# A change to a kernel

A Trainium2 kernel in raw Bass. Each change is traced through the code before it is run; then its result is given, and at the end why.

## The inputs

From the reference program:

~~~python
D_MODEL = 1024
BATCH = 1
SEQ = 256
DEPTH = 2
N_A_LAYERS = DEPTH // 2
N_B_LAYERS = DEPTH - N_A_LAYERS
CONV_WIDTH = 3
FFN_HIDDEN = -(-8 * D_MODEL // (3 * 256)) * 256
N_HEADS = 16
N_KV_GROUPS = 4
HEADS_PER_GROUP = N_HEADS // N_KV_GROUPS
HEAD_DIM = 64
L_CMP = 32
D_CMP = 16
L_SLC = 64
N_SEL = 16
WINDOW = 512
CMP_HIDDEN = 256
Q_BLOCK = 64
N_KV_SETS = 6
RMS_EPS = 1e-5
NEG_INF = -1e30
FORCE_BONUS = 1e4
DEPTH_2 = 1
ATTN_WIDTH = D_MODEL // 2
ATTN_HEAD_DIM = 64
N_ATTN_HEADS = ATTN_WIDTH // ATTN_HEAD_DIM
MLSTM_WIDTH = D_MODEL - ATTN_WIDTH
N_MLSTM_HEADS = 4
MLSTM_HEAD_DIM = MLSTM_WIDTH // N_MLSTM_HEADS
MLSTM_CHUNK = 64
CONV_WIDTH_2 = 4
DILATED_PATTERNS = ((128, 1), (512, 4), (2048, 16))
ATTN_BLOCK = 128
ATTN_SCALE = ATTN_HEAD_DIM ** -0.5
D_FF = ((8 * D_MODEL // 3 + 255) // 256) * 256
N_MOD = 6
RMS_EPS_2 = 1e-6
IN_COLS = sum(IN_SPLITS)
_drawn_inputs = setup_inputs
def setup_inputs(seed=0):
    out = dict(first_inputs(seed))
    for name, value in second_inputs(seed + 1).items():
        if name != "x":
            out[name + "_2"] = value
    return out
def setup_inputs(seed=0):
    import zlib
    import numpy as np
    out = dict(_drawn_inputs(seed))
    spreads = {}
    factors = {'kv_norm': 7.14,
     'cmp_pe_k': 8.0,
     'cmp_pe_v': 8.0,
     'b_norm': 8.0,
     'f_norm': 2.959,
     'g_mix_2': 4.337,
     'b_conv_2': 64.0,
     'b_igate_2': 200.0,
     'q_norm_g_2': 8.0,
     'k_norm_g_2': 8.0,
     'mlstm_norm_g_2': 19.65,
     'g_ffn_2': 4.078}
    for name, (base, spread) in spreads.items():
        noise = np.random.default_rng([zlib.crc32(name.encode()), seed]).standard_normal(out[name].shape)
        drawn = base * np.exp(spread * noise) if base else spread * noise
        out[name] = __import__('jax').numpy.asarray(drawn.astype(out[name].dtype))
    for name, factor in factors.items():
        out[name] = (out[name] * factor).astype(out[name].dtype)
    return out
~~~

## The kernel

This version passes the check below. Parts that the changes do not touch are left out, as marked.

~~~python
from contextlib import ExitStack
import concourse.bass as bass
from concourse import mybir
F32 = mybir.dt.float32
F32R = mybir.dt.float32r
ALU = mybir.AluOpType
ACT = mybir.ActivationFunctionType
AX_X = mybir.AxisListType.X
P = 128
T = 256
TT = T // P
D = 1024
KT = D // P
FFN = 2816
FT = FFN // P
NH, NG = 16, 4
HD = 64
NH2 = 8
NM = 4
NEG = -1e30
SLOPES = [2.0 ** (-8.0 * (h + 1) / NH) for h in range(NH)]
# ... lines 22 to 64 left out
def layer_kernel(nc, t, out, last_stage=7):
    ctx = ExitStack()
    def sb(name, shape, dt=F32, on=ctx):
        return on.enter_context(nc.sbuf_tensor(name, shape, dt))
    def sem(name):
        return ctx.enter_context(nc.semaphore(name))
# ... lines 71 to 74 left out
    opa_hi = sb("opa_hi", [P, KT, T], F32R)
    opa_lo = sb("opa_lo", [P, KT, T], F32R)
# ... lines 77 to 81 left out
    ident = sb("ident", [P, P])
# ... lines 83 to 91 left out
    qg_hi = sb("qg_hi", [P, KT, 48], F32R)
    qg_lo = sb("qg_lo", [P, KT, 48], F32R)
    if_raw = sb("if_raw", [P, KT, 8])
    if_hi = sb("if_hi", [P, KT, 8], F32R)
# ... lines 96 to 104 stand in the diff
    dil_count = sb("dil_count", [P, 384])
    dil_mask = sb("dil_mask", [P, 384])
    lstm_mask = sb("lstm_mask", [P, 384])
    sel4 = sb("sel4", [NM, NM, P])
    small = sb("small", [P, 64])
    cfac = sb("cfac", [P, TT, NH])
    over = ExitStack()
    ada_acc = sb("ada_acc", [P, 6 * D], on=over)
    ada_raw = sb("ada_raw", [P, 2, D], on=over)
    over.close()
    over = ExitStack()
    qk_a = sb("qk_a", [P, KT, T], on=over)
    v_a = sb("v_a", [P, TT, 512], on=over)
    qk_m = sb("qk_m", [P, KT, T], on=over)
    v_m = sb("v_m", [P, TT, 512], on=over)
    og_s = sb("og_s", [P, NM, T], on=over)
    a_col = sb("a_col", [P, TT, NM], on=over)
    comb = sb("comb", [16, 2, T], on=over)
    sb("pad_a", [P, 8192 - 7168 - 8 - 512], on=over)
    ctx.push(over)
    over_b = ExitStack()
    opb_hi = sb("opb_hi", [P, KT, T], F32R, on=over_b)
    opb_lo = sb("opb_lo", [P, KT, T], F32R, on=over_b)
    d_raw = sb("d_raw", [P, 2, 2, D], on=over_b)
    d_hi = sb("d_hi", [P, 2, D], F32R, on=over_b)
# ... lines 130 to 142 stand in the diff
    kc_blk = sb("kc_blk", [P, NG, 2, 16], on=over_b)
    w2_k = sb("w2_k", [P, 2, 2, HD], on=over_b)
    w2_v = sb("w2_v", [P, 2, HD], on=over_b)
    over_b.close()
    over_b = ExitStack()
    e_dil = sb("e_dil", [P, 3, 384], on=over_b)
    pt_dil = sb("pt_dil", [P, 2, 384], on=over_b)
    rows = sb("rows", [NM, 7, T], on=over_b)
    ones_row = sb("ones_row", [NM, T], on=over_b)
    decay = sb("decay", [P, NM, 384], on=over_b)
    l_abs = sb("l_abs", [P, NM, T], on=over_b)
    l_emt = sb("l_emt", [P, NM, T], on=over_b)
    l_sq = sb("l_sq", [P, NM, T], on=over_b)
    mix = sb("mix", [P, KT, T], on=over_b)
    over_b.close()
    over_b = ExitStack()
# ... lines 159 to 161 left out
    ps = ctx.enter_context(nc.psum_tensor("ps", [P, 8, 512], F32))
# ... lines 163 to 174 left out
    opa_hi_made, opa_made = sem("opa_hi_made"), sem("opa_made")
# ... lines 176 to 190 left out
    kc_done, kc_made = sem("kc_done"), sem("kc_made")
    gate_done, gate_exp, gate_turned, gates_made = (sem("gate_done"), sem("gate_exp"), sem("gate_turned"),
                                                    sem("gates_made"))
    cs_done, cs_shift, cs_exp, cs_made = sem("cs_done"), sem("cs_shift"), sem("cs_exp"), sem("cs_made")
# ... lines 195 to 201 stand in the diff
    og_made = sem("og_made")
    if_done, if_in, if_abs = sem("if_done"), sem("if_in"), sem("if_abs")
    rows_made, a_turned, a_made = sem("rows_made"), sem("a_turned"), sem("a_made")
    m_cast, arg_made, decay_made, emt_made = (sem("m_cast"), sem("arg_made"), sem("decay_made"),
# ... lines 206 to 217 left out
    def pair(bank, n=T):
# ... lines 219 to 240 left out
    q_t = ybuf
    r_next = gu[:, 0, 0, :]
    r_sq = gu[:, 0, 1, :]
    pct = gu[:, 0, :, :]
# ... lines 245 to 256 stand in the diff
    B_FILL = {"b": 4, "n3": 12}
    def piece_ready(eng, n, j):
        if n == 0:
            eng.wait_ge(xres_made, 4)
# ... lines 261 to 295 left out
    def load_params(eng, part):
        loads = []
        for name, n in (("a_norm", 8), ("kv_norm", 8), ("b_norm", 8), ("f_norm", 16), ("final_norm", 8),
                        ("g_mix_2", 8), ("g_ffn_2", 8), ("c_2", 8), ("a_conv", 24), ("w_conv_2", 32),
                        ("b_conv_2", 8), ("b_ada_2", 48), ("mlstm_norm_g_2", 4)):
            src = t[name]
            if len(src.shape) == 3:
                src = src.rearrange("a j (k p) -> (a j k) p", p=P)
            elif len(src.shape) == 2:
                src = src.rearrange("a (k p) -> (a k) p", p=P)
            else:
                src = src.rearrange("(k p) -> k p", p=P)
# ... lines 308 to 317 left out
        for dst, src in loads[part::2]:
            eng.dma_start(dst, src).then_inc(par_loaded, 16)
    block = ctx.enter_context(nc.Block())
    @block.sync
    def _(sp):
# ... lines 323 to 342 left out
        def load_d(f, c, slot):
            src = down_weight(f).rearrange("(c j p) n -> p c j n", j=2, p=P)
            sp.dma_start(d_raw[:, slot:slot + 1, :, :], src[:, bass.ds(c, 1), :, :]).then_inc(d_loaded[slot], 16)
# ... lines 346 to 388 left out
    def _(pool):
# ... lines 390 to 409 left out
        for a, lo, w in ((1, 0, 256), (0, 256, 128)):
# ... lines 411 to 421 left out
        for h in range(NH - 1, -1, -1):
            last = pool.tensor_scalar(cmp_bias[:, :, h, :], cd, SLOPES[h], None, ALU.mult)
# ... lines 424 to 433 left out
        for lo, w in ((0, 256), (256, 128)):
# ... lines 435 to 444 left out
        for m in range(6 * KT):
# ... lines 446 to 450 left out
            else:
# ... lines 452 to 454 left out
                ins = pool.tensor_tensor(acc, acc, raw, ALU.add)
# ... lines 456 to 486 left out
    def _(act):
# ... lines 488 to 527 left out
        def split_d(dslot, slot, loaded, free, j):
# ... lines 529 to 531 left out
            act.activation(d_hi[:, dslot, :], d_raw[:, slot, j, :], ACT.Copy).then_inc(d_hi_made, 1)
        def ffn(f):
            g0, d0, c0, dc0 = FFNS[f], FT * f, CHUNK_OF[FFNS[f]], FT // 2 * f
            def step(i, r, tail=False, first=False):
# ... lines 536 to 546 left out
                act.activation(hid_hi[:, r % 2, :], gu[:, r % 2, 1, :], ACT.Copy).then_inc(hid_hi_made, 1)
                if tail:
                    split_g(g0 + 20 + r + 2)
                else:
# ... lines 551 to 553 left out
                    act.activation(part_view(g_hi, g0 + r, True), raw_cols(c % 2, r % 2, True),
                                   ACT.Copy).then_inc(g_hi_made, 1)
# ... lines 556 to 589 left out
        act.activation(qg_hi[:, :, :], qg_raw[:, :, :], ACT.Copy).then_inc(side_hi, 1)
        act.activation(if_hi[:, :, :], if_raw[:, :, :], ACT.Copy).then_inc(side_hi, 1)
        root(0)
        act.activation(csil[:, :], par_col("c_2", 0, 8), ACT.Silu).then_inc(csil_made, 1)
        for i in range(8):
# ... lines 595 to 597 left out
            act.activation(gu[:, i % 2, 0, :], ps[:, gbank(CV + i), 0:T], ACT.Copy).then_inc(c_copied, 1)
            split_g(CV + i + 2)
        for s in range(4):
            split_g(BG + s + 2)
            act.wait_ge(g_evac, BG + s + 1)
            act.activation(opb_hi[:, 2 * s:2 * s + 2, :], ybuf[:, 2 * s:2 * s + 2, :], ACT.Copy).then_inc(opb_hi_made, 1)
# ... lines 604 to 606 left out
        if last_stage >= 3:
# ... lines 608 to 614 left out
            for s in range(6):
# ... lines 616 to 619 left out
                if s < 2:
# ... lines 621 to 623 left out
                    act.activation(x[HD:P, :, 0, 0:T - 1], tiles[0:HD, :, 1:T], ACT.Copy).then_inc(kv_copied, 1)
                elif s in (2, 4):
                    k = k_dup[:, (s - 2) // 2, :, :].rearrange("p (t two) n -> p t two n", two=2)
                    act.activation(k[0:HD, :, 0, :], tiles[0:HD], ACT.Copy)
                    act.activation(k[HD:P, :, 0, :], tiles[0:HD], ACT.Copy).then_inc(kv_copied, 1)
# ... lines 629 to 635 left out
            for a in range(2):
                src = ps[:, 1, a * 64:(a + 1) * 64].rearrange("p (g n) -> p g n", g=NG)
                act.activation(vrep[:, a, :].rearrange("p (g h n) -> p g h n", g=NG, h=4),
                               src.unsqueeze(2).to_broadcast([P, NG, 4, 16]), ACT.Silu).then_inc(cmp_hid_silu, 1)
            act.wait_ge(gate_scaled, 1)
            act.activation(gate_row, gate_row, ACT.Exp, scale=-1.0).then_inc(gate_exp, 1)
            split_g(WO)
            split_g(WO + 1)
            act.wait_ge(cs_shift, 1)
# ... lines 645 to 666 stand in the diff
        if last_stage >= 5:
            for j in range(4):
                squares(4, j)
                for k in (2 * j, 2 * j + 1):
                    ins = act.activation(qk_m[:, k, :], xres[:, k, :], ACT.Square, scale=par_col("final_norm", k))
# ... lines 672 to 674 left out
            act.activation(r_next, r_next, ACT.Sqrt, bias=eps[:, 1:2]).then_inc(rms_made, 1)
            hi_of_y([(opa_hi, opa_hi_made, Y_BASE[5], 0)])
            for s in range(14):
                g = MX + s
                act.wait_ge(g_done, g + 1)
                if MX_QM <= g < MX_VM:
# ... lines 681 to 683 left out
                    act.activation(zpad[:, :, 4:T + 4], pair(gbank(g)), ACT.Copy).then_inc(z_copied, 1)
# ... lines 685 to 688 left out
                if s == 1:
# ... lines 690 to 692 left out
                    act.activation(rows[:, 5, :], rows[:, 5, :], ACT.Exp, scale=-1.0).then_inc(if_abs, 1)
                if s == 2:
                    act.wait_ge(if_abs, 2)
                    act.activation(rows[:, 5, :], rows[:, 5, :], ACT.Ln, bias=1.0).then_inc(if_abs, 1)
                if 2 <= s < 6:
                    j = s - 2
                    act.wait_ge(qk_ss, j + 1)
                    act.activation(ybuf[:, 2 * j:2 * j + 2, :], pair(j % 2), ACT.Ln, scale=1.0 / HD,
                                   bias=eps[:, 1:2]).then_inc(qk_root, 1)
                if s == 5:
                    act.wait_ge(qk_root, 4)
                    for j in range(4):
                        y = ybuf[:, 2 * j:2 * j + 2, :]
                        act.activation(y, y, ACT.Exp, scale=-0.5).then_inc(qk_root, 1)
# ... lines 707 to 712 left out
                    act.activation(og_s[:, 2 * n:2 * n + 2, :], pair(gbank(g)), ACT.Sigmoid).then_inc(og_made, 1)
        if last_stage >= 6:
            for h in range(NH2 + 4):
                if h >= 5 and h % 2 == 1:
                    j = (h - 5) // 2
                    act.wait_ge(pv_done, NH + 2 * j + 2)
# ... lines 719 to 730 stand in the diff
                act.activation(l_emt[:, m, :], ps[:, m, T:2 * T], ACT.Exp, scale=-1.0).then_inc(emt_made, 1)
                act.activation(decay[:, m, 0:256], decay[:, m, 0:256], ACT.Exp, bias=a_col[:, 0, m:m + 1])
                act.activation(decay[:, m, 256:384], decay[:, m, 256:384], ACT.Exp,
                               bias=a_col[:, 1, m:m + 1]).then_inc(decay_made, 1)
# ... lines 735 to 743 left out
            act.activation(mix[:, 0:4, :], ps[:, 0:4, 0:T], ACT.Ln, scale=1.0 / P, bias=eps[:, 1:2]).then_inc(lroot_made, 1)
            act.wait_ge(lroot_made, 1)
            for m in range(NM):
                act.activation(mix[:, m, :], mix[:, m, :], ACT.Exp, scale=-0.5).then_inc(lroot_made, 1)
            for m in range(NM):
                act.wait_ge(mix_made, m + 1)
                act.activation(opa_hi[:, 4 + m, :], mix[:, 4 + m, :], ACT.Copy).then_inc(opa_hi_made, 1)
# ... lines 751 to 760 left out
    def _(dve):
        links = [0]
        def own(ins):
            links[0] += 1
            ins.then_inc(dve_own, 1)
            dve.wait_ge(dve_own, links[0])
        def split_g(g):
# ... lines 768 to 771 left out
            dve.tensor_tensor(part_view(g_lo, g, paired), raw_step(g), part_view(g_hi, g, paired).bitcast(F32),
                              ALU.subtract).then_inc(g_lo_made, 1)
        def add_squares(n, pieces=(1, 2, 3)):
            buf = qk_m if n == 5 else ybuf
            for j in pieces:
# ... lines 777 to 780 left out
                ins = dve.tensor_tensor(buf[:, 0:2, :], buf[:, 0:2, :], buf[:, 2 * j:2 * j + 2, :], ALU.add)
# ... lines 782 to 785 left out
        def norm_parts(scale, fills):
            for hi, lo, hi_signal, hi0, lo_signal, gain, bias in fills:
# ... lines 788 to 792 left out
                for k in range(KT):
# ... lines 794 to 797 left out
                    if bias is None:
                        ins = dve.tensor_tensor(lo[:, k, :], ybuf[:, k, :], h, ALU.subtract)
                    else:
                        ins = dve.scalar_tensor_tensor(out=lo[:, k, :], in0=ybuf[:, k, :], scalar=mod_col(bias + k),
                                                       in1=h, op0=ALU.add, op1=ALU.subtract)
                    ins.then_inc(lo_signal, 1)
        def gained_lo(j, hi, lo, hi_signal, hi0, lo_signal, gain, first=0):
            for k in (2 * j, 2 * j + 1):
                dve.wait_ge(hi_signal, hi0 + k + 1)
                dve.scalar_tensor_tensor(out=lo[:, k, :], in0=xres[:, k, :], scalar=par_col(gain, first + k),
                                         in1=hi[:, k, :].bitcast(F32), op0=ALU.mult,
                                         op1=ALU.subtract).then_inc(lo_signal, 1)
# ... lines 810 to 812 left out
        def fill_a(fill, gain, bias=None):
            return (opa_hi, opa_lo, opa_hi_made, 8 * A_FILL[fill], opa_made, gain, bias)
        def split_d(dslot, slot, n, j):
            dve.wait_ge(d_hi_made, n)
            dve.tensor_tensor(d_lo[:, dslot, :], d_raw[:, slot, j, :], d_hi[:, dslot, :].bitcast(F32),
                              ALU.subtract).then_inc(d_lo_made, 1)
        def ffn(f, norm, fill=None, gain=None, bias=None):
            g0, d0, c0, dc0 = FFNS[f], FT * f, CHUNK_OF[FFNS[f]], FT // 2 * f
            def step(i, r, tail):
# ... lines 822 to 834 left out
                dve.tensor_tensor(hid_lo[:, r % 2, :], u, hid_hi[:, r % 2, :].bitcast(F32),
                                  ALU.subtract).then_inc(hid_lo_made, 1)
# ... lines 837 to 839 left out
                else:
                    c = c0 + (r + 2) // 2
                    dve.wait_ge(g_hi_made, s4 + (g0 + r + 3))
                    dve.tensor_tensor(part_view(g_lo, g0 + r, True), raw_cols(c % 2, r % 2, True),
                                      part_view(g_hi, g0 + r, True).bitcast(F32), ALU.subtract).then_inc(g_lo_made, 1)
# ... lines 845 to 871 left out
            for j in range(4):
# ... lines 873 to 876 left out
                for k in (2 * j, 2 * j + 1):
                    ins = dve.scalar_tensor_tensor(out=xres[:, k, :], in0=pair(j)[:, k % 2, :], scalar=mod_col(40 + k),
# ... lines 879 to 893 left out
        for n, (hi, lo, raw) in enumerate(((qg_hi, qg_lo, qg_raw), (if_hi, if_lo, if_raw))):
# ... lines 895 to 910 left out
        for s in range(4):
# ... lines 912 to 917 left out
            dve.tensor_tensor(opb_lo[:, 2 * s:2 * s + 2, :], y, opb_hi[:, 2 * s:2 * s + 2, :].bitcast(F32),
                              ALU.subtract).then_inc(opb_made, 1)
# ... lines 920 to 935 left out
        if last_stage >= 3:
            dve.memset(kc_blk[:, :, :, :], 0.0).then_inc(kc_zeroed, 1)
            dve.memset(x_cmp[:, :, :, 256:288], 0.0).then_inc(pad_made, 1)
            dve.memset(x_cmp[HD:P, :, :, 255:256], 0.0).then_inc(pad_made, 1)
# ... lines 940 to 945 left out
            def cmp_blocks(w):
                pe = par_col("cmp_pe_v" if w else "cmp_pe_k", 0, 16)
                for q in range(2):
                    x = x_cmp[:, w, :, 16 * q:16 * q + 256].rearrange("p g (n l two) -> p l g n two", l=8, two=2)
                    e = pe[:, 8 * q:8 * q + 8].unsqueeze(2).unsqueeze(3).to_broadcast([P, 8, NG, 16])
                    dve.tensor_tensor(b_cmp[:, 8 * q:8 * q + 8, :, :], x[:, :, :, :, 0], e, ALU.add).then_inc(b_cmp_made, 1)
            for s in range(6):
# ... lines 953 to 962 left out
                else:
# ... lines 964 to 971 left out
                    else:
                        k = k_dup[:, (s - 2) // 2, :, :].rearrange("p (t two) n -> p t two n", two=2)
                        dve.tensor_copy(k[0:HD, :, 1, :], kv[HD:P])
                        dve.tensor_copy(k[HD:P, :, 1, :], kv[HD:P]).then_inc(k_copied, 1)
# ... lines 976 to 996 left out
            dve.reciprocal(gates[:, :, :], gates[:, :, :]).then_inc(gates_made, 1)
# ... lines 998 to 1000 left out
            for b in range(2):
                dve.tensor_copy(kc_blk[HD * b:HD * b + HD, :, b, :],
                                ps[HD * b:HD * b + HD, 2, 0:64].rearrange("p (g n) -> p g n", g=NG)).then_inc(kc_made, 1)
            for half in range(2):
                v = ps[:, 2, HD * (1 + half):HD * (2 + half)].unsqueeze(1).to_broadcast([P, 8, HD])
                dve.tensor_tensor(vc_blk[:, 8 * half:8 * half + 8, :], v, blk16.unsqueeze(2).to_broadcast([P, 8, HD]),
# ... lines 1007 to 1010 left out
            own(dve.tensor_tensor(ctmp, ps[:, 4, :], cmp_bias[:, :, :, :].rearrange("p a h n -> p (a h n)"), ALU.add))
            own(dve.tensor_reduce(cmax, c4(ctmp), AX_X, ALU.max))
            dve.tensor_tensor(c4(ctmp), c4(ctmp), cmax.unsqueeze(2).to_broadcast([P, 32, 16]),
                              ALU.subtract).then_inc(cs_shift, 1)
            dve.wait_ge(cs_exp, 1)
            own(dve.tensor_reduce(cmax, c4(ctmp), AX_X, ALU.add))
            own(dve.reciprocal(cmax, cmax))
            dve.wait_ge(gates_made, 1)
            gate0 = gates[:, :, :].rearrange("p a (h b) -> p a h b", b=3)[:, :, :, 0]
            own(dve.tensor_tensor(cfac[:, :, :], cmax.rearrange("p (a h) -> p a h", a=TT), gate0, ALU.mult))
            own(dve.tensor_tensor(cfac[:, :, :], cfac[:, :, :], any_vis[:, :].unsqueeze(2).to_broadcast([P, TT, NH]),
# ... lines 1022 to 1058 stand in the diff
        if last_stage >= 5:
            add_squares(4)
            add_squares(5)
            split_g(MX + 1)
            dve.wait_ge(ss_done, 6)
            own(dve.tensor_scalar(rstd[:, :], ps[:, 0, 0:T], 1.0 / D, 1e-5, ALU.mult, ALU.add))
            own(dve.reciprocal(rstd[:, :], rstd[:, :]))
# ... lines 1066 to 1068 left out
            own(dve.reciprocal(r_next, r_next))
            own(dve.tensor_tensor(r_next, r_next, rstd[:, :], ALU.mult))
            norm_parts(r_next, [fill_a("n5", lambda k: gmod[:, k:k + 1], 0)])
            for k in range(KT):
                ins = dve.scalar_tensor_tensor(out=xres[:, k, :], in0=xres[:, k, :], scalar=par_col("final_norm", k),
# ... lines 1074 to 1078 left out
            for s in range(14):
# ... lines 1080 to 1087 left out
                elif g < MX_VM:
                    n = g - MX_QM
                    dve.wait_ge(z_copied, n + 1)
                    for a in range(2):
# ... lines 1092 to 1099 left out
                        for w in (1, 2, 3):
                            ins = dve.scalar_tensor_tensor(out=u, in0=z[:, 1 + w:T + 1 + w],
# ... lines 1102 to 1109 left out
                if s == 1:
                    dve.wait_ge(if_done, 1)
                    dve.wait_ge(side_loaded, 64)
                    for i in range(2):
                        dve.tensor_scalar(rows[:, i, :], ps[0:NM, 2, i * T:(i + 1) * T], if_bias[:, i:i + 1], None,
                                          ALU.add).then_inc(if_in, 1)
                if s < 13:
                    split_g(g + 2)
                if s == 4:
# ... lines 1119 to 1126 left out
                    dve.tensor_tensor(rows[:, 6, :], rows[:, 2, :], rows[:, 4, :], ALU.add).then_inc(rows_made, 1)
                if s == 10:
                    dve.wait_ge(a_turned, 1)
                    dve.tensor_copy(a_col[:, :, :], ps[:, 2, 0:8].rearrange("p (a n) -> p a n", a=TT)).then_inc(a_made, 1)
                if s in (10, 11):
                    for j in (2 * s - 20, 2 * s - 19):
                        dve.wait_ge(qk_root, 5 + j)
                        for k in (2 * j, 2 * j + 1):
                            ins = dve.scalar_tensor_tensor(out=qk_a[:, k, :], in0=qk_a[:, k, :],
# ... lines 1136 to 1138 left out
        if last_stage >= 6:
            for h in range(NH2 + 4):
                if 2 <= h < NH2 + 2:
                    p = h - 2
                    dve.wait_ge(exp_made, NH + p + 1)
# ... lines 1144 to 1155 stand in the diff
                    dve.wait_ge(consts, c_dil)
# ... lines 1157 to 1163 stand in the diff
                if h >= 5 and h % 2 == 1:
                    j = (h - 5) // 2
                    dve.wait_ge(opa_hi_made, 8 * A_FILL["mix"] + j + 1)
                    dve.tensor_tensor(opa_lo[:, j, :], ps[:, 6 + j % 2, 0:T], opa_hi[:, j, :].bitcast(F32),
                                      ALU.subtract).then_inc(opa_made, 1)
# ... lines 1169 to 1173 left out
            for m in range(NM):
                dve.wait_ge(m_cast, m + 1)
                dve.tensor_tensor(decay[:, m, 0:256], ps[:, m, 0:T], lstm_mask[:, 0:256], ALU.add)
                dve.tensor_tensor(decay[:, m, 256:384], ps[:, m, P:T], lstm_mask[:, 256:384], ALU.add).then_inc(arg_made, 1)
# ... lines 1178 to 1187 left out
            for m in range(NM):
# ... lines 1189 to 1193 left out
                dve.wait_ge(opa_hi_made, 8 * A_FILL["mix"] + 5 + m)
                dve.tensor_tensor(opa_lo[:, 4 + m, :], x, opa_hi[:, 4 + m, :].bitcast(F32),
                                  ALU.subtract).then_inc(opa_made, 1)
            for s in range(4):
                dve.wait_ge(g_done, MO + s + 1)
                for a in range(2):
                    k = 2 * s + a
                    ins = dve.scalar_tensor_tensor(out=xres[:, k, :], in0=pair(gbank(MO + s))[:, a, :],
# ... lines 1202 to 1217 left out
    def _(pe):
        def g_step(g, hi, lo, ready, tokens_out=False, slots=None, bank=None, waited=False):
# ... lines 1220 to 1226 left out
            for k in range(KT):
                ready(k)
                for a in range(2):
                    for n, (w, x) in enumerate(((g_hi, hi), (g_hi, lo), (g_lo, hi))):
                        wt, xt = w[:, slot, k, :], x[:, k, :]
                        st = dict(start=(k == 0 and a == 0 and n == 0), stop=(k == KT - 1 and n == 2),
                                  skip_group_check=True)
# ... lines 1234 to 1249 left out
        def filled(signal, before, per=1):
# ... lines 1251 to 1253 left out
        def sum_squares(n):
            pe.wait_ge(sq_added, n + 1)
            src, at = (qk_m, T) if n == 5 else (ybuf, 0)
# ... lines 1257 to 1259 left out
        def ffn(f, norm, hi, lo, ready):
# ... lines 1261 to 1271 left out
            def d_step(i, r, s):
# ... lines 1273 to 1277 left out
                for a in range(KT):
                    for n, (w, x) in enumerate(((d_hi, hid_hi), (d_hi, hid_lo), (d_lo, hid_hi))):
                        mm = pe.matmul(pair(a // 2)[:, a % 2, :], w[:, r % 2, a * P:(a + 1) * P], x[:, r % 2, :],
                                       start=(s == 0 and a % 2 == 0 and n == 0), stop=(s == FT - 1 and n == 2),
                                       skip_group_check=True)
# ... lines 1283 to 1309 left out
        pe.transpose(ps[:, 4, P:NROWS], prow[0:NROWS - P, 1, :], ident[0:NROWS - P, 0:NROWS - P]).then_inc(par_turned, 1)
        for s in range(8):
            g_step(CV + s, opa_hi, opa_lo, a_filled("n0") if s == 0 else no_wait)
            if s == 0:
                sum_squares(0)
        for s in range(4):
            g_step(BG + s, opa_hi, opa_lo, no_wait)
# ... lines 1317 to 1320 left out
        if last_stage >= 3:
            for s in range(6):
                g_step(KV + s, opa_hi, opa_lo, a_filled("n2") if s == 0 else no_wait, tokens_out=s in (3, 5))
# ... lines 1324 to 1358 left out
            for half in range(2):
                for a in range(2):
                    mm = pe.matmul(ps[:, 2, HD * (1 + half):HD * (2 + half)], vrep[:, a, half * P:(half + 1) * P],
# ... lines 1362 to 1364 left out
            pe.wait_ge(g_evac, evacs(QG + 3))
            for j in range(NH // 2):
                for a in range(TT):
                    at = (a * NH + 2 * j) * 16
# ... lines 1369 to 1421 stand in the diff
            ffn(1, 3, opb_hi, opb_lo, filled(opb_made, B_FILL["n3"]))
        if last_stage >= 5:
            sum_squares(4)
            sum_squares(5)
# ... lines 1426 to 1431 left out
            for s in range(14):
                g = MX + s
                g_step(g, opa_hi, opa_lo, a_filled("n5") if s == 0 else no_wait,
# ... lines 1435 to 1450 left out
                if s == 8:
                    pe.wait_ge(rows_made, 1)
                    for a in range(TT):
                        mm = pe.transpose(ps[:, 2, NM * a:NM * a + NM], rows[:, 3, a * P:(a + 1) * P], ident[0:NM, 0:NM])
                    mm.then_inc(a_turned, 1)
        if last_stage >= 6:
            pe.wait_ge(qk_made, 4)
            def dil_scores(h):
                if h >= 2:
                    pe.wait_ge(shifted, NH + h - 1)
                lo, j = HD * (h % 2), h // 2
                for a, at, w in ((1, 0, 256), (0, 256, 128)):
                    mm = pe.matmul(ps[:, h % 2, at:at + w], qk_a[lo:lo + HD, j, a * P:(a + 1) * P],
                                   qk_a[lo:lo + HD, 4 + j, 0:w], start=True, stop=True)
                mm.then_inc(scored, 1)
            for h in range(3):
                dil_scores(h)
# ... lines 1468 to 1481 stand in the diff
                o = ps[lo:lo + HD, 6 + j % 2, 0:T]
                pe.matmul(o, v_a[:, 0, h * HD:(h + 1) * HD], pt_dil[:, h % 2, 0:256], start=True, stop=False,
                          skip_group_check=True)
# ... lines 1485 to 1491 stand in the diff
                pe.wait_ge(lsq_made, m + 1)
                pe.matmul(ps[:, m, 0:T], ones[:, :], l_sq[:, m, :], start=True, stop=True).then_inc(lss_done, 1)
            pe.wait_ge(a_made, 1)
            for m in range(NM):
# ... lines 1496 to 1514 left out
            for s in range(4):
                g_step(MO + s, opa_hi, opa_lo, a_filled("mix") if s == 0 else no_wait, waited=False)
# ... lines 1517 to 1542 left out
~~~

## The check

Each version is built for the chip and then run in the instruction-level simulator with its race detector on. The run must end, and the outputs must be finite and agree with the reference within bounds. A version can fail by a data race, a semaphore race, a deadlock, NaN or inf, wrong values, a read of memory that it has not written, or a refusal by the build. The simulator fills memory that was never written with NaN and refuses most reads of bytes that still belong to an earlier tile. The race detector takes semaphore waits and drains, with what follows from them, as order. Queue order serves between TensorE's matmuls and transposes, except in the row-tile case below; on another engine it does not order a compute instruction's write after an earlier compute instruction's read, whatever the distance. It also counts as data races, when nothing orders them, two engines on one PSUM bank and 32-partition quadrant, reads included; two matmuls from different row tiles of one tiling mode into one bank and quadrant; and two Pool instructions in which different Q7 cores both read or both write the same 16 partitions, the cores being counted from each operand's start partition. A wait on an engine's compute instruction covers its earlier compute instructions. Most reads of SBUF or PSUM bytes last written under another tensor's name are refused, padding included.

## Change 1, to the kernel above

~~~diff
--- before.py
+++ after.py
@@ -96,9 +96,9 @@
     if_lo = sb("if_lo", [P, KT, 8], F32R)
     if_bias = sb("if_bias", [NM, 2])
     gates = sb("gates", [P, TT, 48])
-    nmax = sb("nmax", [P, 3, 4])
-    zsum = sb("zsum", [P, 3, 4])
-    fac = sb("fac", [P, 3, 4])
+    nmax = sb("nmax", [P, 2, 8])
+    zsum = sb("zsum", [P, 2, 8])
+    fac = sb("fac", [P, 2, 8])
     dist = sb("dist", [P, 384])
     cmp_bias = sb("cmp_bias", [P, TT, NH, 16])
     any_vis = sb("any_vis", [P, TT])
@@ -130,13 +130,18 @@
     d_lo = sb("d_lo", [P, 2, D], F32R, on=over_b)
     over_b.close()
     over_b = ExitStack()
-    e_buf = sb("e_buf", [P, 3, 768], on=over_b)
-    pt_buf = sb("pt_buf", [P, 2, 384], on=over_b)
+    e_even = sb("e_even", [P, 2, 768], on=over_b)
+    pt_buf = sb("pt_buf", [P, 2, 768], on=over_b)
     bias_h = sb("bias_h", [P, 2, 384], on=over_b)
     sb("pad_b", [P, 4096 - 3840], on=over_b)
     k_dup = sb("k_dup", [P, 2, NG, T], on=over_b)
     v_tok = sb("v_tok", [P, 2, TT, T], on=over_b)
-    x_cmp = sb("x_cmp", [P, 2, NG, 288], on=over_b)
+    over_x = ExitStack()
+    x_cmp = sb("x_cmp", [P, 2, NG, 288], on=over_x)
+    over_x.close()
+    e_odd = sb("e_odd", [P, 2, 768], on=over_b)
+    c_tmp = sb("c_tmp", [P, 2 * T], on=over_b)
+    sb("pad_x", [P, 2 * NG * 288 - 2 * 768 - 2 * T], on=over_b)
     b_cmp = sb("b_cmp", [P, 16, NG, 16], on=over_b)
     vc_blk = sb("vc_blk", [P, NH, HD], on=over_b)
     hid_cmp = sb("hid_cmp", [P, 2, 2, NG, 16], on=over_b)
@@ -195,7 +200,7 @@
     pct_done, pct_made = sem("pct_done"), sem("pct_made")
     bias_made = sem("bias_made")
     scored, shifted, exp_made, scaled = sem("scored"), sem("shifted"), sem("exp_made"), sem("scaled")
-    pt_done, pt_slc, pt_win, pv_done = sem("pt_done"), sem("pt_slc"), sem("pt_win"), sem("pv_done")
+    pt_done, pt_copied, pv_done = sem("pt_done"), sem("pt_copied"), sem("pv_done")
     comb_done = sem("comb_done")
     z_copied, conv_made = sem("z_copied"), sem("conv_made")
     qk_sq, qk_ss, qk_root, qk_made = sem("qk_sq"), sem("qk_ss"), sem("qk_root"), sem("qk_made")
@@ -245,12 +250,18 @@
     gate_row = gu[0:48, 0, 0, :]
     vrep = gu[:, 1, :, :]
     r_col = small[:, 10:12]
-    ctmp = e_buf[:, 2, 0:2 * T]
+    ctmp = c_tmp[:, :]
     blk16 = small[:, 0:8]
     cmax = small[:, 16:48]
     def kv_tiles(s):
         return gu[:, s % 4 // 2 if s >= 2 else s, :, :]
     q_gain = small[:, 8:9]
+    def e_of(h):
+        return (e_odd if h // 2 % 2 else e_even)[:, h % 2, :]
+    SOFTMAX = ((1, 0, 0, 256), (1, 1, 256, 256), (0, 0, 512, 128), (0, 1, 640, 128))
+    def pt_at(b, e, n):
+        at = (e * 2 + b) * 384 + n * P
+        return ps[:, 4 + at // 512, at % 512:at % 512 + P]
     def c4(ap):
         return ap.rearrange("p (x n) -> p x n", n=16)
     A_FILL = {"n0": 0, "n1": 1, "n2": 2, "attn": 3, "n5": 4, "mix": 5, "n6": 6}
@@ -645,22 +656,28 @@
             act.activation(ctmp, ctmp, ACT.Exp).then_inc(cs_exp, 1)
             act.wait_ge(pct_done, 1)
             act.activation(pct[:, :, :].rearrange("p a n -> p (a n)"), ps[:, 7, :], ACT.Copy).then_inc(pct_made, 1)
-            for h in range(NH + 4):
-                if h >= 5 and h % 2 == 1:
-                    j = (h - 5) // 2
-                    act.wait_ge(pv_done, 2 * j + 2)
-                    act.activation(opa_hi[:, j, :], ps[:, 6 + j % 2, 0:T], ACT.Copy).then_inc(opa_hi_made, 1)
-                if 2 <= h < NH + 2:
-                    act.wait_ge(pt_done, h - 1)
-                    act.activation(pt_buf[:, 0, :], ps[:, 4, 0:384], ACT.Copy).then_inc(pt_slc, 1)
-                if h < NH:
-                    act.wait_ge(shifted, h + 1)
-                    for a, b, lo, w in ((1, 0, 0, 256), (1, 1, 256, 256), (0, 0, 512, 128), (0, 1, 640, 128)):
-                        e = e_buf[:, h % 3, lo:lo + w]
-                        i = 2 * a + b
-                        last = act.activation(e, e, ACT.Exp, bias=nmax[:, h % 3, i:i + 1], scale=-1.0,
-                                              accum_out=zsum[:, h % 3, i:i + 1])
-                    last.then_inc(exp_made, 1)
+            def exps(j, e):
+                h = 2 * j + e
+                act.wait_ge(shifted, h + 1)
+                for a, b, lo, w in SOFTMAX:
+                    x = e_of(h)[:, lo:lo + w]
+                    i = 4 * e + 2 * a + b
+                    last = act.activation(x, x, ACT.Exp, bias=nmax[:, j % 2, i:i + 1], scale=-1.0,
+                                          accum_out=zsum[:, j % 2, i:i + 1])
+                last.then_inc(exp_made, 1)
+            for j in range(NH // 2 + 2):
+                if j < NH // 2:
+                    exps(j, 0)
+                if 1 <= j < NH // 2 + 1:
+                    for e in range(2):
+                        act.wait_ge(pt_done, 2 * j - 1 + e)
+                        src = ps[:, 4:7, :].rearrange("p b n -> p (b n)")[:, e * 768:(e + 1) * 768]
+                        act.activation(pt_buf[:, e, :], src, ACT.Copy).then_inc(pt_copied, 1)
+                if j < NH // 2:
+                    exps(j, 1)
+                if j >= 2:
+                    act.wait_ge(pv_done, 2 * j - 2)
+                    act.activation(opa_hi[:, j - 2, :], ps[:, 7, j % 2 * T:j % 2 * T + T], ACT.Copy).then_inc(opa_hi_made, 1)
             product_and_gained(WO, 3, opb_hi, opb_hi_made, "f_norm", 8)
         if last_stage >= 4:
             ffn(1)
@@ -719,12 +736,13 @@
                     act.activation(opa_hi[:, j, :], ps[:, 6 + j % 2, 0:T], ACT.Copy).then_inc(opa_hi_made, 1)
                 if 2 <= h < NH2 + 2:
                     act.wait_ge(pt_done, NH + h - 1)
-                    act.activation(pt_dil[:, h % 2, :], ps[:, 4 + h % 2, 0:384], ACT.Copy).then_inc(pt_slc, 1)
+                    act.activation(pt_dil[:, h % 2, :], ps[:, 4 + h % 2, 0:384], ACT.Copy).then_inc(pt_copied, 1)
                 if h < NH2:
                     act.wait_ge(shifted, NH + h + 1)
                     for a, lo, w in ((1, 0, 256), (0, 256, 128)):
                         e = e_dil[:, h % 3, lo:lo + w]
-                        last = act.activation(e, e, ACT.Exp, bias=nmax[:, h % 3, a:a + 1], scale=-1.0)
+                        last = act.activation(e, e, ACT.Exp, bias=nmax[:, h % 2, 2 * (h // 2 % 2) + a:2 * (h // 2 % 2) + a + 1],
+                                              scale=-1.0)
                     last.then_inc(exp_made, 1)
             for m in range(NM):
                 act.wait_ge(arg_made, m + 1)
@@ -1022,37 +1040,36 @@
                                   ALU.mult))
             f = cfac[:, :, :].rearrange("p a h -> p (a h)")
             dve.tensor_tensor(c4(ctmp), c4(ctmp), f.unsqueeze(2).to_broadcast([P, 32, 16]), ALU.mult).then_inc(cs_made, 1)
-            for h in range(NH + 4):
-                if 2 <= h < NH + 2:
-                    p = h - 2
-                    dve.wait_ge(exp_made, p + 1)
-                    own(dve.reciprocal(fac[:, p % 3, :], zsum[:, p % 3, :]))
-                    g2 = gates[:, :, 3 * p + 1:3 * p + 3]
-                    f4 = fac[:, p % 3, :].rearrange("p (a b) -> p a b", a=TT)
-                    own(dve.tensor_tensor(f4, f4, g2, ALU.mult))
-                    for a, b, lo, w in ((1, 0, 0, 256), (1, 1, 256, 256), (0, 0, 512, 128), (0, 1, 640, 128)):
-                        e = e_buf[:, p % 3, lo:lo + w]
-                        i = 2 * a + b
-                        last = dve.tensor_scalar(e, e, fac[:, p % 3, i:i + 1], None, ALU.mult)
-                    last.then_inc(scaled, 1)
-                if h < NH:
-                    dve.wait_ge(scored, h + 1)
-                    dve.wait_ge(bias_made, h + 1)
-                    for a, b, lo, w in ((1, 0, 0, 256), (1, 1, 256, 256), (0, 0, 512, 128), (0, 1, 640, 128)):
-                        i = 2 * a + b
-                        src = ps[:, 2 * (h % 2) + (1 - a), b * w:(b + 1) * w]
-                        bias = bias_h[:, h % 2, 0:256] if a else bias_h[:, h % 2, 256:384]
-                        last = dve.tensor_tensor_reduce(e_buf[:, h % 3, lo:lo + w], src, bias, -1.0, 3.0e38,
-                                                        ALU.add, ALU.min, nmax[:, h % 3, i:i + 1])
-                    last.then_inc(shifted, 1)
-                if 2 <= h < NH + 2:
-                    dve.wait_ge(pt_done, h - 1)
-                    dve.tensor_copy(pt_buf[:, 1, :], ps[:, 5, 0:384]).then_inc(pt_win, 1)
-                if h >= 5 and h % 2 == 1:
-                    j = (h - 5) // 2
-                    dve.wait_ge(opa_hi_made, 8 * A_FILL["attn"] + j + 1)
-                    dve.tensor_tensor(opa_lo[:, j, :], ps[:, 6 + j % 2, 0:T], opa_hi[:, j, :].bitcast(F32),
-                                      ALU.subtract).then_inc(opa_made, 1)
+            for j in range(NH // 2 + 2):
+                if 1 <= j < NH // 2 + 1:
+                    p, s = j - 1, (j - 1) % 2
+                    dve.wait_ge(exp_made, 2 * p + 2)
+                    own(dve.reciprocal(fac[:, s, :], zsum[:, s, :]))
+                    g8 = gates[:, :, 6 * p:6 * p + 6].rearrange("p a (e c) -> p e a c", c=3)[:, :, :, 1:3]
+                    f8 = fac[:, s, :].rearrange("p (e a b) -> p e a b", e=2, a=TT)
+                    own(dve.tensor_tensor(f8, f8, g8, ALU.mult))
+                    for e in range(2):
+                        for a, b, lo, w in SOFTMAX:
+                            x = e_of(2 * p + e)[:, lo:lo + w]
+                            i = 4 * e + 2 * a + b
+                            last = dve.tensor_scalar(x, x, fac[:, s, i:i + 1], None, ALU.mult)
+                        last.then_inc(scaled, 1)
+                if j < NH // 2:
+                    for e in range(2):
+                        h = 2 * j + e
+                        dve.wait_ge(scored, h + 1)
+                        dve.wait_ge(bias_made, h + 1)
+                        for a, b, lo, w in SOFTMAX:
+                            i = 4 * e + 2 * a + b
+                            src = ps[:, 2 * e + (1 - a), b * w:(b + 1) * w]
+                            bias = bias_h[:, e, 0:256] if a else bias_h[:, e, 256:384]
+                            last = dve.tensor_tensor_reduce(e_of(h)[:, lo:lo + w], src, bias, -1.0, 3.0e38,
+                                                            ALU.add, ALU.min, nmax[:, j % 2, i:i + 1])
+                        last.then_inc(shifted, 1)
+                if j >= 2:
+                    dve.wait_ge(opa_hi_made, 8 * A_FILL["attn"] + j - 1)
+                    dve.tensor_tensor(opa_lo[:, j - 2, :], ps[:, 7, j % 2 * T:j % 2 * T + T],
+                                      opa_hi[:, j - 2, :].bitcast(F32), ALU.subtract).then_inc(opa_made, 1)
             add_product(WO, opb_hi, opb_lo, opb_hi_made, B_FILL["n3"], opb_made, "f_norm", 8)
         if last_stage >= 4:
             ffn(1, 3)
@@ -1144,12 +1161,13 @@
                     for a, lo, w in ((1, 0, 256), (0, 256, 128)):
                         e = e_dil[:, p % 3, lo:lo + w]
                         last = dve.tensor_tensor_reduce(e, e, dil_count[:, lo:lo + w], 1.0, 0.0, ALU.mult, ALU.add,
-                                                        zsum[:, p % 3, a:a + 1])
+                                                        zsum[:, 0, 2 * (p % 3) + a:2 * (p % 3) + a + 1])
                     own(last)
-                    own(dve.reciprocal(fac[:, p % 3, 0:2], zsum[:, p % 3, 0:2]))
+                    f = 2 * (p % 3)
+                    own(dve.reciprocal(fac[:, 0, f:f + 2], zsum[:, 0, f:f + 2]))
                     for a, lo, w in ((1, 0, 256), (0, 256, 128)):
                         e = e_dil[:, p % 3, lo:lo + w]
-                        last = dve.tensor_scalar(e, e, fac[:, p % 3, a:a + 1], None, ALU.mult)
+                        last = dve.tensor_scalar(e, e, fac[:, 0, f + a:f + a + 1], None, ALU.mult)
                     last.then_inc(scaled, 1)
                 if h < NH2:
                     dve.wait_ge(scored, NH + h + 1)
@@ -1157,7 +1175,7 @@
                     for a, lo, w in ((1, 0, 256), (0, 256, 128)):
                         last = dve.tensor_tensor_reduce(e_dil[:, h % 3, lo:lo + w], ps[:, h % 2, lo:lo + w],
                                                         dil_mask[:, lo:lo + w], -1.0, 3.0e38, ALU.add, ALU.min,
-                                                        nmax[:, h % 3, a:a + 1])
+                                                        nmax[:, h % 2, 2 * (h // 2 % 2) + a:2 * (h // 2 % 2) + a + 1])
                     last.then_inc(shifted, 1)
                 if h == NH2 + 2:
                     split_g(MO + 1)
@@ -1369,53 +1387,52 @@
                     mm = pe.matmul(ps[:, 4, at:at + 32], q_t[:, j, a * P:(a + 1) * P],
                                    kc_blk[:, j // 2, :, :].rearrange("p b n -> p (b n)"), start=True, stop=True)
             mm.then_inc(cs_done, 1)
-            def scores(h):
-                if h >= 2:
-                    pe.wait_ge(shifted, h - 1)
-                lo, g = HD * (h % 2), h // 4
+            def scores(j):
+                if j >= 1:
+                    pe.wait_ge(shifted, 2 * j)
                 for a, w in ((1, 256), (0, 128)):
-                    for b in range(2):
-                        mm = pe.matmul(ps[:, 2 * (h % 2) + (1 - a), b * w:(b + 1) * w],
-                                       q_t[lo:lo + HD, h // 2, a * P:(a + 1) * P], k_dup[lo:lo + HD, b, g, 0:w],
+                    for e in range(2):
+                        lo = HD * e
+                        mm = pe.matmul(ps[:, 2 * e + (1 - a), 0:2 * w].rearrange("p (b n) -> p b n", b=2),
+                                       q_t[lo:lo + HD, j, a * P:(a + 1) * P], k_dup[lo:lo + HD, :, j // 2, 0:w],
                                        start=True, stop=True)
-                mm.then_inc(scored, 1)
+                        if a == 0:
+                            mm.then_inc(scored, 1)
             pe.wait_ge(kc_made, 4)
             pe.wait_ge(gates_made, 1)
             scores(0)
-            scores(1)
             pe.wait_ge(cs_made, 1)
             for q in range(2):
                 for a in range(TT):
                     mm = pe.transpose(ps[:, 7, (2 * q + a) * P:(2 * q + a + 1) * P],
                                       ctmp[:, a * T + q * P:a * T + (q + 1) * P], ident[:, :])
             mm.then_inc(pct_done, 1)
-            scores(2)
-            for h in range(NH):
-                pe.wait_ge(scaled, h + 1)
-                if h >= 1:
-                    pe.wait_ge(pt_slc, h)
-                    pe.wait_ge(pt_win, h)
-                e = e_buf[:, h % 3, :]
-                for b in range(2):
-                    for lo, at in ((512 + b * P, 0), (b * 256, P), (b * 256 + P, 2 * P)):
-                        mm = pe.transpose(ps[:, 4 + b, at:at + P], e[:, lo:lo + P], ident[:, :])
-                mm.then_inc(pt_done, 1)
-                if h + 3 < NH:
-                    scores(h + 3)
-                pe.wait_ge(pt_slc, h + 1)
-                pe.wait_ge(pt_win, h + 1)
-                pe.wait_ge(pct_made, 1)
-                j, lo, v = h // 2, HD * (h % 2), HD * (h // 4)
+            scores(1)
+            for j in range(NH // 2):
+                for e in range(2):
+                    pe.wait_ge(scaled, 2 * j + e + 1)
+                    x = e_of(2 * j + e)
+                    for b in range(2):
+                        for n, lo in enumerate((512 + b * P, b * 256, b * 256 + P)):
+                            mm = pe.transpose(pt_at(b, e, n), x[:, lo:lo + P], ident[:, :])
+                    mm.then_inc(pt_done, 1)
+                if j + 2 < NH // 2:
+                    scores(j + 2)
+                pe.wait_ge(pt_copied, 2 * j + 2)
+                if j == 0:
+                    pe.wait_ge(pct_made, 1)
                 if j >= 2:
                     pe.wait_ge(opa_made, 8 * A_FILL["attn"] + j - 1)
-                o = ps[lo:lo + HD, 6 + j % 2, 0:T]
-                n = 0
+                v, c = HD * (j // 2), j % 2 * T
                 for b in range(2):
-                    for s, ob, pb in ((0, o, pt_buf[:, b, 0:256]), (1, o[:, P:T], pt_buf[:, b, 256:384])):
-                        pe.matmul(ob, v_tok[:, b, s, v:v + HD], pb, start=(n == 0), stop=False, skip_group_check=True)
-                        n += 1
-                pe.matmul(o, vc_blk[:, h, :], pct[:, h // 8, :], start=False, stop=True,
-                          skip_group_check=True).then_inc(pv_done, 1)
+                    for s in range(2):
+                        for e in range(2):
+                            pe.matmul(ps[HD * e:HD * e + HD, 7, c + s * P:c + T], v_tok[:, b, s, v:v + HD],
+                                      pt_buf[:, e, b * 384 + 256 * s:b * 384 + 256 + 128 * s],
+                                      start=(b == 0 and s == 0), stop=False, skip_group_check=True)
+                for e in range(2):
+                    pe.matmul(ps[HD * e:HD * e + HD, 7, c:c + T], vc_blk[:, 2 * j + e, :], pct[:, j // 4, :],
+                              start=False, stop=True, skip_group_check=True).then_inc(pv_done, 1)
             for s in range(4):
                 g_step(WO + s, opa_hi, opa_lo, a_filled("attn") if s == 0 else no_wait)
         if last_stage >= 4:
@@ -1468,14 +1485,14 @@
             for h in range(NH2):
                 pe.wait_ge(scaled, NH + h + 1)
                 if h >= 2:
-                    pe.wait_ge(pt_slc, NH + h - 1)
+                    pe.wait_ge(pt_copied, NH + h - 1)
                 e = e_dil[:, h % 3, :]
                 for lo, at in ((256, 0), (0, P), (P, 2 * P)):
                     mm = pe.transpose(ps[:, 4 + h % 2, at:at + P], e[:, lo:lo + P], ident[:, :])
                 mm.then_inc(pt_done, 1)
                 if h + 3 < NH2:
                     dil_scores(h + 3)
-                pe.wait_ge(pt_slc, NH + h + 1)
+                pe.wait_ge(pt_copied, NH + h + 1)
                 j, lo = h // 2, HD * (h % 2)
                 if j >= 2:
                     pe.wait_ge(opa_made, 8 * A_FILL["mix"] + j - 1)
@@ -1485,7 +1502,7 @@
                 pe.matmul(o[:, P:T], v_a[:, 1, h * HD:(h + 1) * HD], pt_dil[:, h % 2, 256:384], start=False, stop=True,
                           skip_group_check=True).then_inc(pv_done, 1)
             pe.wait_ge(shifted, NH + NH2)
-            pe.wait_ge(pt_slc, NH + NH2)
+            pe.wait_ge(pt_copied, NH + NH2)
             pe.wait_ge(conv_ready_made, 4)
             pe.wait_ge(opa_made, 8 * A_FILL["mix"] + 4)
             def lstm_squares(m):
~~~

### Trace

1. The hunks, in order.
- `nmax`, `zsum`, `fac` go from [P,3,4] to [P,2,8].
- `e_buf` becomes `e_even`, `e_odd` and `c_tmp`. `pt_buf` widens to [P,2,768]. `e_odd` and `c_tmp` lie over `x_cmp`.
- `pt_slc` and `pt_win` merge into `pt_copied`.
- `ctmp` moves to `c_tmp`. New helpers: `e_of`, `SOFTMAX`, `pt_at` (banks 4 to 6).
- The ACT attention loop runs per pair j. It copies banks 4 to 6 into `pt_buf` and reads `ps[:, 7, j%2*T:...]`.
- ACT stage 6 gets a new `nmax` index.
- The DVE attention loop runs per pair, loses its `pt_buf` copy and reads bank 7.
- DVE stage 6 gets new `zsum`, `fac` and `nmax` indices.
- PE: `scores(j)` per pair, transposes into `pt_at`, PV output into bank 7 halves. The wait on `pt_slc`/`pt_win` before the transposes is gone.
- PE stage 6 renames semaphores.

2. Space. Before: 2304+768+768+256 = 4096 words ahead of `k_dup`. After: 1536+1536+768+256 = 4096. Over `x_cmp` (2·4·288 = 2304): 1536+512+256 = 2304. Offsets are unchanged.

3. Names over `x_cmp`. `ctmp` is first written by `dve.tensor_tensor(ctmp, ps[:, 4, :], ...)`, then read. `e_odd` is written by `tensor_tensor_reduce` at h=2 over columns 0:256, 256:512, 512:640 and 640:768, all 768, before ACT reads it. The printed readers of `x_cmp` are in `cmp_blocks` on DVE. The `own(...)` links on the compressed softmax, which cover earlier DVE instructions, come before the `e_odd` write. The waits ahead of the first `ctmp` write (lines 1007 to 1010) are left out.

4. `pt_at` and banks. at = (2e+b)·384 + 128n runs from 0 to 1408, and each piece is 128 wide on a 128 boundary, so none crosses a bank. Head e=0 covers flat 0:768: bank 4 and bank 5 columns 0:256. Head e=1 covers 768:1536: bank 5 columns 256:512 and bank 6. Bank 5 holds both heads.

5. Can ACT read bank 5 while PE writes it? PE at j=0 does this:
- `wait_ge(scaled, 1)`, six transposes for e=0, `pt_done`=1.
- `wait_ge(scaled, 2)`, then e=1, b=0: at=768 is bank 5 column 256 and at=896 is bank 5 column 384, on all 128 partitions.

ACT at j=1, e=0 waits `pt_done >= 2*1-1+0 = 1` and reads flat 0:768, which includes bank 5 columns 0:256. That wait covers only the e=0 transposes.

Does something earlier on ACT cover the e=1 transposes? Just before, `exps(1, 0)` waits `shifted >= 3`. DVE gives that after `scored >= 3`, which comes from `scores(1)`. PE issues `scores(1)` before the loop, so it says nothing of the e=1 transposes.

In the other direction, PE's first wait on the copy is `pe.wait_ge(pt_copied, 2*j+2)`, after both heads' transposes.

The Trainium skill, PSUM — Partial Sum Buffer, states that two engines on one bank and quadrant collide even at disjoint columns. The check counts this as a data race. The pair is unordered by construction, and it recurs at every j from 0 to 7.

6. The removed wait before the transposes. Transposes of pair j+1 overwrite banks 4 to 6. In trip j PE already waited `pt_copied >= 2j+2`, meaning both copies of pair j are done. `pt_buf` is rewritten by ACT after `pt_done >= 2j+3`, whose instruction follows the PV matmuls of pair j on PE. Both hazards are ordered.

7. Bank 7, halves by j%2. PE trip j writes columns c = j%2·256. For j>=2 it waits `opa_made >= 24+j-1`, so DVE has finished tile j-2.

ACT reads tile k in its trip k+2, after `pv_done >= 2k+2`. Is that ordered against PE's PV of k+1, in the other half of bank 7? PV(k+1) waits `pt_copied >= 2k+4`. ACT gives those copies in trip k+2, before the tile-k copy that ends that trip.

For k=0: ACT trip 2 makes `pt_copied` 3 and 4, runs `exps(2,1)`, then reads bank 7 columns 0:256. PE trip 1 waits `pt_copied >= 4` before its PV and writes bank 7 columns 256:512. No wait joins these two.

DVE's read of tile 0 after `opa_hi_made >= 25` is likewise unordered with PV(1). This is a second bank conflict, later than step 5.

The `pct` read of bank 7 is closed by `pe.wait_ge(pct_made, 1)` at j=0.

8. Accumulation in bank 7. `start` is set on b=0, s=0 for each e, whose partitions are 0:64 and 64:128, different quadrants. It clears bits, not data, and the other half's group is already finished. The s=0 operand is 256 wide for an output c:c+256. The s=1 operand, `b*384+256 : b*384+384`, is 128 wide for c+128:c+256. Shapes agree.

9. `scores(j)`.
- Banks are 2e+(1-a): e=0 uses 0 and 1, e=1 uses 2 and 3, so the two row tiles never share a bank.
- Output width is 512 or 256, within one bank.
- The order is a=1 (e0, e1), then a=0, e=0 (`scored` 2j+1), then a=0, e=1 (2j+2). DVE at e=0 reads banks 0 and 1 while PE writes bank 3.
- Reuse waits `shifted >= 2j`.
- `j // 2` equals h//4.

This part is sound.

10. Deadlock and counts.
- DVE trip 0 shifts h=0,1.
- ACT trip 0 makes `exp_made` 2.
- DVE trip 1 scales pair 0, then shifts h=2,3 on `scores(1)`.
- PE trip 0 needs `shifted >= 4` for `scores(2)`, which DVE trip 1 gives.
- ACT trip 9 waits `pv_done >= 16`, the total.
- PE trip 7 waits `opa_made >= 30`, from DVE trip 7.

Correction to the last line: tile 5 gives 30, made at j-2=5, which is DVE trip 7. It follows ACT trip 7's copy, which needs `pv_done >= 12` from PE trip 5, so there is no cycle.

`pt_done`, `pt_copied`, `scored`, `shifted`, `exp_made` and `scaled` each end at 16 = NH, matching the stage 6 waits.

11. Slot reuse of `e_of`, `nmax`, `fac`. DVE writes `e_even` for pair 2 after `scored >= 5`. PE issues `scores(2)` after pair 0's transposes, so the wait covers them. `nmax[:, 0]` is rewritten in DVE trip 2 after `exp_made >= 4`. `zsum[:, 0]` is rewritten by ACT after `shifted >= 5`, which follows the reciprocal of trip 1. Stage 6 `nmax` cycles over four slots and `zsum`/`fac` use columns 0:6 of 8, all in bounds.

12. Weighing. Space, shapes, names and counts close. Two unordered bank sharings remain. The bank 5 conflict between ACT's first `pt_buf` copy and the e=1 transposes lacks an ordering wait on every schedule and arrives at pair 0. The bank 7 conflict follows one pair later. The run is expected to stop on a data race at bank 5.

Verdict before the run: it fails with a data race (chance of passing: 3 in 100).

### Result

The version failed with a data race.

~~~text
PsumBankConflict: PSUM bank conflict (core 0): Activation READ(ps) and the earlier PE WRITE(ps) both use PSUM bank 5, partitions 0-31, and nothing orders them: the earlier instruction is PE instruction #2990 and engine Activation is only synchronized with PE instructions through #2988.
Prior Instruction I-5744 :  PE Matmult out=[dt.float32@ps_set+2944:[[4096, 128], [1, 128]]] in=[dt.float32@ident_set:[[128, 128], [1, 128]], dt.float32@e_even_set+768:[[1536, 128], [1, 128]]] start_tensor_calc=True stop_tensor_calc=True is_transpose=True tile_size=(128, 128) tile_position=(0, 0) 
Current Instruction I-1248 : ACT Activation wait:S[pt_done]>=1 out=[dt.float32@pt_buf_set:[[1536, 128], [1, 768]]] in=[dt.float32@ps_set+2048:[[4096, 128], [1, 768]], 0, 1, 0] func=ActivationFunctionType.Copy  update:S[pt_copied]++1
~~~

## Trying a fix

Step 5 found this fault: ACT's 768-wide read at ps+2048 waits only `pt_done>=1`, while PE #2990 transposes into ps+2944, bank 5 column 384. Both transposes must precede the copies. Step 7's same slip in bank 7 needs PV to wait for the preceding tile's reads.

~~~diff
--- before.py
+++ after.py
@@ -670,6 +670,6 @@
                     exps(j, 0)
                 if 1 <= j < NH // 2 + 1:
+                    act.wait_ge(pt_done, 2 * j)
                     for e in range(2):
-                        act.wait_ge(pt_done, 2 * j - 1 + e)
                         src = ps[:, 4:7, :].rearrange("p b n -> p (b n)")[:, e * 768:(e + 1) * 768]
                         act.activation(pt_buf[:, e, :], src, ACT.Copy).then_inc(pt_copied, 1)
@@ -1422,6 +1422,6 @@
                 if j == 0:
                     pe.wait_ge(pct_made, 1)
-                if j >= 2:
-                    pe.wait_ge(opa_made, 8 * A_FILL["attn"] + j - 1)
+                if j >= 1:
+                    pe.wait_ge(opa_made, 8 * A_FILL["attn"] + j)
                 v, c = HD * (j // 2), j % 2 * T
                 for b in range(2):
~~~

Every copy now follows both heads' transposes, and PV of pair j follows both reads of tile j-1 in bank 7. The stricter waits could deadlock, but ACT and DVE make tile j-1 in trip j+1 from scores and PV that PE issued by trip j-1, plus transposes ahead of the new wait. No count or space changes. The left-out `gbank` mapping and SP's waits before reloading `d_raw` over `e_odd` are the remaining risk. Chance of passing: 85 in 100.

The patched version passed the check.

The pass confirms both waits together: `pt_done >= 2 * j` closes bank 5, and `opa_made >= 24 + j` orders the reads and writes of bank 7. The second edit was not run alone, and the patched version was not run on a chip. The patch cures the fault. It gives up copying head 0 while head 1 is transposed, its bank 4 part included, and PV of pair j no longer overlaps the reads of tile j-1, although the two halves of bank 7 remain.

## Why change 1 failed

The rule is in the Trainium skill, PSUM — Partial Sum Buffer: two engines on one bank and quadrant collide even at disjoint columns. On a chip, overlap would raise `PSUM_COLLISION` and can corrupt the read (not run).

The original kernel signalled `pt_done` after all of a head's writes to banks 4 and 5, and waited on `pt_slc` and `pt_win` before the next transposes. Its output tiles alternated between banks 6 and 7.

The trace in hindsight. No numbered step is contradicted by the runs. Steps 4 and 5 decided it: they put both heads in bank 5, named at=896 as bank 5 column 384, and found that `pt_done >= 1` covers only the e=0 transposes. The bank 7 conflict of step 7 was never reported, since the check stopped earlier; the patched version adds the ordering that step found missing. Step 3 left open the waits ahead of the first `ctmp` write. The patched version keeps the `c_tmp` and `e_odd` overlay on `x_cmp` unchanged and passes, so the check finds no fault in it.

To carry over. When PSUM outputs are repacked so that a piece is not a whole number of 512-column banks, or two tiles come to share one bank, map each piece to its banks and check that a reader's wait covers every earlier write into each bank and quadrant it touches, not only the columns it reads, and that the next write there waits for the read.
